# Pooling and convolution mixer, layer norms and routed expert feed-forward

A Trainium2 kernel in raw Bass, and a series of changes to it. Each change is traced through the code, then its result is given.

The kernel takes 512 prompt tokens and 64 sample tokens through an input projection, pooled and convolved mixing, an output projection with a residual and a layer norm, then a router, 32 experts and a second layer norm. It is written with explicit addresses and semaphores: TensorE makes the products and transposes, ScalarE and VectorE empty PSUM and split operands into high and low parts, and GpSimd gathers and scatters rows. The sync queue loads the expert weights that `LOADS` lists into a ring of `EARLY_BLOCKS + 1` blocks, of which the last lies on the bytes of `x_tok`. `HOME` gives the block of a load and `LANDED` the count awaited on that block's `block_loaded` semaphore. `block_free` holds a load until the earlier contents of its block have been used.

## The inputs

The reference program's inputs, by name, type and shape:

~~~text
x_prompt: float32 [1, 512, 1024]
x_sample: float32 [8, 8, 1024]
state_pool: float32 [8, 15, 512]
state_conv: float32 [8, 2, 512]
w_in: float32 [1024, 2048]
w_pool_map: float32 [4, 128, 128]
pool_scale: float32 [512]
conv_w: float32 [3, 512]
w_out: float32 [1024, 1024]
ln1_g: float32 [1024]
ln1_b: float32 [1024]
w_group: float32 [1024, 4]
b_group: float32 [4]
w_expert: float32 [1024, 32]
b_expert: float32 [32]
w1: float32 [32, 1024, 512]
w3: float32 [32, 1024, 512]
w2: float32 [32, 512, 1024]
ln2_g: float32 [1024]
ln2_b: float32 [1024]
~~~

## The kernel

This version passes the check below. Parts that the changes do not touch are left out, as marked.

~~~python
from contextlib import ExitStack
import concourse.bass as bass
from concourse import mybir
F32 = mybir.dt.float32
F32R = mybir.dt.float32r
BF16 = mybir.dt.bfloat16
I32 = mybir.dt.int32
ALU = mybir.AluOpType
ACT = mybir.ActivationFunctionType
AX = mybir.AxisListType
P = 128
D = 1024
KD = D // P
SEQ = 512
NB, NS = 8, 8
T = SEQ + NB * NS
HALF = T // 2
NT = 5
ROWS = [P, P, P, P, NB * NS]
DP = 512
NG = DP // P
HIST, CHIST = 15, 2
PV = HIST + SEQ
VEXT = PV + NB * (HIST + NS)
PU = CHIST + SEQ
UEXT = PU + NB * (CHIST + NS)
VTAIL = HIST * (1 + NB)
UTAIL = CHIST * (1 + NB)
EG, EPG = 4, 8
E = EG * EPG
NR = EG + E
F = 512
KF = F // P
SLOTS = 64
XTILES = (2 * T) // SLOTS
TILES = E + 1 + XTILES
NQ = (T - 1) // SLOTS
ALPHA = 2.0 ** 0.25
EPS = 1e-5
PAIR = 2 * SLOTS
PAIRS = E // 2
EARLY_BLOCKS = 10
YR, ZR = 4, 4
FAR = 8192.0
BLK = KD * F
FH = F // 2
DH = D // 2
KH = KD // 2
B1, B3, BY, BHT = 0, 1, 2, 5
BX, BXT = (3, 6), (4, 7)
SECOND = (4, 6)
SCRATCH = 1024
BASE = SCRATCH + 128
X_AT = BASE
BLOCKS_AT = X_AT + 4 * NT * D
MIX_AT = BLOCKS_AT + 4 * EARLY_BLOCKS * BLK
HOT_AT = MIX_AT + 4 * NT * D
SMALL_AT = HOT_AT + 3 * D
EARLY = 5
SHARED = 8
STAGGERED = E - 2
def order_of_loads():
    loads = []
    for t in range(E + 1):
        loads += [(kind, t) for kind in ("w1", "w3")]
        loads += [("w2", s) for s in ([t - 1] if t < STAGGERED else [t - 1, t] if t == STAGGERED else [t]) if s >= 0]
    return [(kind, t) for kind, t in loads if t != SHARED + 1]
LOADS = order_of_loads()
PLACE = {load: n for n, load in enumerate(LOADS)}
ORDERED = PLACE["w1", EARLY]
HOME = [n % (EARLY_BLOCKS + 1) for n in range(len(LOADS))]
LANDED = [16 * (n // (EARLY_BLOCKS + 1) + 1) for n in range(len(LOADS))]
def place(kind, t):
    n = PLACE[kind, SHARED if t == SHARED + 1 else t]
    return HOME[n], LANDED[n]
MORE = [HOME[n] for n in (-3, -2, -1)]
MORE_LANDED = [16 * HOME.count(b) for b in MORE]
def build(nc, x_prompt, x_sample, state_pool, state_conv, w_in, w_pool_map, pool_scale, conv_w, w_out,
          ln1_g, ln1_b, w_group, b_group, w_expert, b_expert, w1, w3, w2, ln2_g, ln2_b,
          y_prompt, y_sample, pool_prompt, conv_prompt, pool_sample, conv_sample):
    ctx = ExitStack()
    with ctx:
        def sem(name):
            return ctx.enter_context(nc.semaphore(name))
        x1_dram = nc.dram_tensor("x1_rows", (T, D), F32).ap()
        first_dram = nc.dram_tensor("first_outputs", (T, D), F32).ap()
        first_rows = first_dram.rearrange("t (g d) -> (t g) d", g=2)
        prompt_rows = y_prompt[0].rearrange("t (g d) -> (t g) d", g=2)
        sample_rows = y_sample.rearrange("b s (g d) -> (b s g) d", g=2)
        def at(name, offset, *shape, dt=F32):
            return nc.alloc_sbuf_tensor_at(name, [P, *shape], dt, offset=offset)
        x_tok = at("x_tok", X_AT, NT, D)
        eleventh = at("eleventh_block", X_AT, BLK)
        blocks = at("blocks", BLOCKS_AT, EARLY_BLOCKS, BLK)
        here = BLOCKS_AT
        xT = []
        for part in ("high", "low"):
            xT.append(at(f"xT_{part}", here, KD, T, dt=F32R))
            here += 4 * KD * T
        w_part = []
        for part in ("high", "low"):
            w_part.append(at(f"w_in_{part}", here, 2, KD, P, dt=F32R))
            here += 4 * 2 * KD * P
        mix_high = at("mix_high", here, KD, T, dt=F32R)
        wout_part = [[at("w_out_high0", BLOCKS_AT + 4 * 6 * BLK, KD, DP, dt=F32R),
                      at("w_out_low0", BLOCKS_AT + 4 * 7 * BLK, KD, DP, dt=F32R)],
                     [at("w_out_high1", BLOCKS_AT, KD, DP, dt=F32R),
                      at("w_out_low1", BLOCKS_AT + 4 * 8 * BLK, KD, DP, dt=F32R)]]
        mix_low = at("mix_low", MIX_AT, KD, T, dt=F32R)
        mix_part = [mix_high, mix_low]
        io_flat = at("io", MIX_AT, 6 * D)[:, :]
        hot_first = at("hot_first", HOT_AT, 2, NT, SLOTS)
        final_row = at("final_row", HOT_AT + 4 * NT * PAIR, TILES, dt=I32)
        sample_row = at("sample_row", HOT_AT + 4 * NT * PAIR + 224, TILES, dt=I32)
        prev_mem = at("prev", MIX_AT, ZR, DH)
        ln2 = at("ln2", MIX_AT + 4 * (ZR + 2) * DH, 2, DH)
        ye_more = at("ye_more", MIX_AT + 4 * (ZR + 4) * DH, 2, DH)
        xe_odd = at("xe_odd", MIX_AT + 4 * ZR * DH, 2, DH)
        small = [SMALL_AT]
        def sb(name, shape, dt=F32):
            offset, n = small[0], {F32: 4, I32: 4, BF16: 2}[dt]
            for size in shape[1:]:
                n *= size
            small[0] += (n + 31) // 32 * 32
            return nc.alloc_sbuf_tensor_at(name, shape, dt, offset=offset)
        equal_at = small[0]
        equal = sb("equal", [P, 2 * NT, SLOTS])
        token_row = nc.alloc_sbuf_tensor_at("token_row", [P, TILES], I32, offset=equal_at)
        pair_row = nc.alloc_sbuf_tensor_at("pair_row", [P, PAIRS + 1], I32, offset=equal_at + 224)
        silu = nc.alloc_sbuf_tensor_at("silu", [P, FH], F32, offset=equal_at + 1024)[:, :]
        second_row = nc.alloc_sbuf_tensor_at("second_row", [P, 1], I32, offset=equal_at + 384)
        row_idx = [nc.alloc_sbuf_tensor_at(f"row_idx{j}", [P, 2], I32, offset=equal_at + 320 + 32 * j) for j in range(2)]
        ln1 = sb("ln1", [P, 2, D])
        h_rows = sb("h_rows", [P, FH])[:, :]
        hT = sb("hT", [P, 2, P])[:, :, :]
        ye_mem = sb("ye", [P, 2, DH])
        ident = sb("ident", [P, P])
        before_at = small[0]
        before = sb("before", [P, P], BF16)
        order = nc.alloc_sbuf_tensor_at("order", [1, E], I32, offset=before_at)
        ones = sb("ones", [P, P], BF16)
        iota = sb("iota", [P, SLOTS])
        slots = sb("slots", [P, SLOTS], BF16)
        rev = sb("rev", [P, EPG])
        edges = sb("edges", [P, NQ])
        tokval = sb("tokval", [P, NT])
        row_shift = sb("row_shift", [P, 1])
        chan = sb("chan", [P, NG, 4])
        logits = sb("logits", [P, NT, NR])
        stats = sb("stats", [P, 2, 6])
        mv = sb("mv", [P, 2])
        rstd = sb("rstd", [P, NT, 2])
        std = sb("std", [P, 1])
        eps = sb("eps", [P, 2])
        gates = sb("gates", [P, NT, 2])
        first_slot = sb("first_slot", [P, 2 * NT])
        first_row = sb("first_row", [P, TILES], I32)
        slot_gate = sb("slot_gate", [P, TILES])
        slot_first = sb("slot_first", [P, TILES])
        extra = sb("extra", [1, XTILES + 1], I32)
        def block_at(b):
            return eleventh[:, :] if b == EARLY_BLOCKS else blocks[:, b, :]
        def in_block(b):
            return block_at(b).rearrange("p (k f) -> p k f", k=KD)
        def out_block(b):
            return block_at(b).rearrange("p (k d) -> p k d", k=KF)
        ye = [ye_mem[:, u, :] for u in range(2)] + [ye_more[:, u, :] for u in range(2)]
        prev = [prev_mem[:, w, :] for w in range(ZR)]
        ye_flat = ye_mem[:, :, :].rearrange("p a b -> p (a b)")
        w_map = ye_flat[:, 0:NG * P].rearrange("p (g e) -> p g e", g=NG)
        w_router = ye_flat[:, DP:DP + KD * NR].rearrange("p (k c) -> p k c", k=KD)
        far_val = ye_flat[:, 2 * DP - NT:2 * DP]
        b_router = ye_flat[:, DP + KD * NR:DP + KD * NR + NR]
        win_a = blocks[:, 7, :].rearrange("p (k c) -> p k c", k=KD)
        win_b = blocks[:, 8, :].rearrange("p (k c) -> p k c", k=KD)
        area = blocks[:, 5:7, :].rearrange("p a b -> p (a b)")
        vext = [area[:, i * VEXT:(i + 1) * VEXT] for i in range(2)]
        wsum = [area[:, (2 + i) * VEXT:(3 + i) * VEXT] for i in range(2)]
        pooled = area[:, 4 * VEXT:4 * VEXT + T]
        mixT = io_flat[:, 0:2 * NG * T].rearrange("p (j t) -> p j t", j=2 * NG)
        x1T = io_flat[:, NT * D:NT * D + D].rearrange("p (k t) -> p k t", k=KD)
        here = 2 * NG * T
        vtail = io_flat[:, here:here + NG * VTAIL].rearrange("p (j t) -> p j t", j=NG)
        here += NG * VTAIL
        poolT = io_flat[:, here:here + NG * NB * HIST].rearrange("p (j t) -> p j t", j=NG)
        here += NG * NB * HIST
        convT = io_flat[:, here:here + NG * NB * CHIST].rearrange("p (j t) -> p j t", j=NG)
        here += NG * NB * CHIST
        utail = io_flat[:, here:here + NG * UTAIL].rearrange("p (j t) -> p j t", j=NG)
        equal_flat = equal[:, :, :].rearrange("p a c -> p (a c)")
        pool_rows = ln1[:, 0, 0:DP]
        conv_rows = ln1[:, 0, DP:2 * DP]
        chan_rows = ln1[:, 1, 0:DP]
        counts = equal_flat[:, 0:HIST]
        xe = ln1[:, 0, :].rearrange("p (g d) -> p g d", g=2)
        xe_of = [xe, xe_odd[:, :, :]]
        xeT = ln1[:, 1, :].rearrange("p (k s) -> p k s", k=KD)
        def router_memory():
            areas = [[3264, NT * D]]
            def take(*shape):
# ... lines 201 to 207 left out
                if len(shape) > 1:
                    v = v.rearrange(f"p ({' '.join(names)}) -> p {' '.join(names)}",
                                    **dict(zip(names[1:], shape[1:])))
                return v
            return take
        take = router_memory()
        picked = take(NT, 2, E)
# ... lines 215 to 229 left out
        hot_col = io_flat[:, 0:640].rearrange("p (a c) -> p a c", a=10)
        hot_tile = io_flat[:, 640:640 + 10 * TILES].rearrange("p (a c) -> p a c", a=10)
        slot_val = io_flat[:, 1152:1152 + 30 * TILES].rearrange("p (a b c) -> p a b c", a=10, b=3)
        over = io_flat[:, 0:XTILES * E].rearrange("p (a e) -> p a e", a=XTILES)
        over_n = take(XTILES)
        ps = ctx.enter_context(nc.psum_tensor("ps", [P, 8, 512], F32))
# ... lines 236 to 256 left out
        wout_is_high, wout_is_low = sem("wout_is_high"), sem("wout_is_low")
        tail_turned, tail_kept = sem("tail_turned"), sem("tail_kept")
        tail_stored = sem("tail_stored")
        out_done, out_kept = sem("out_done"), sem("out_kept")
        x1_ready, x1_stored = sem("x1_ready"), sem("x1_stored")
# ... lines 262 to 273 left out
        extra_ready, order_ready = sem("extra_ready"), sem("order_ready")
        block_loaded = [sem(f"block_loaded{b}") for b in range(EARLY_BLOCKS + 1)]
        hot_ready = sem("hot_ready")
        fetched = sem("fetched")
# ... lines 278 to 300 left out
        def wait(eng, semaphore, value):
            if not (isinstance(value, int) and value == 0):
                eng.wait_ge(semaphore, value)
        turn_banks = [4, 5, 0, 1, 2, 3, 4, 5, 2, 3]
        def token_rows(tensor_prompt, tensor_sample, j):
            if j < NT - 1:
                return tensor_prompt[0, j * P:(j + 1) * P, :]
            return tensor_sample.rearrange("b s d -> (b s) d")
        @block.sync
        def _(sp):
            win = w_in.rearrange("(p k) c -> p k c", k=KD)
            wout = w_out.rearrange("(j p) d -> p j d", p=P)
            def load_x(j):
                sp.dma_start(x_tok[0:ROWS[j], j, :], token_rows(x_prompt, x_sample, j)).then_inc(x_loaded[j], 16)
            def load_values(c):
                sp.dma_start(win_a[:, :, c * P:(c + 1) * P], win[:, :, c * P:(c + 1) * P]).then_inc(value_loaded[c], 16)
# ... lines 317 to 323 left out
            sp.dma_start(pool_rows[0:NB * HIST, :], state_pool.rearrange("b h c -> (b h) c")).then_inc(rows_loaded, 16)
            sp.dma_start(conv_rows[0:NB * CHIST, :], state_conv.rearrange("b h c -> (b h) c")).then_inc(rows_loaded, 16)
            sp.dma_start(chan_rows[0:3, :], conv_w).then_inc(rows_loaded, 16)
            sp.dma_start(chan_rows[3:4, :], pool_scale.rearrange("(a c) -> a c", a=1)).then_inc(rows_loaded, 16)
            sp.dma_start(w_map[:, :, :], w_pool_map.rearrange("g c e -> c g e")).then_inc(rows_loaded, 16)
            sp.dma_start(win_b, win[:, :, 2 * DP:3 * DP]).then_inc(win_loaded[0], 16)
            sp.dma_start(w_router[:, :, 0:EG], w_group.rearrange("(p k) c -> p k c", k=KD)).then_inc(router_loaded, 16)
            sp.dma_start(w_router[:, :, EG:NR], w_expert.rearrange("(p k) c -> p k c", k=KD)).then_inc(router_loaded, 16)
# ... lines 332 to 336 left out
            def load_in(b, w, e):
                src = w[e] if isinstance(e, int) else w[bass.DynSlice(e, 1)].rearrange("e d f -> (e d) f")
                if isinstance(e, int) and e == 0:
                    sp.dma_start(in_block(b).rearrange("p (g c) f -> p g c f", g=2),
                                 src.rearrange("(g p c) f -> p g c f", g=2, c=KH)).then_inc(block_loaded[b], 16)
                else:
                    sp.dma_start(in_block(b), src.rearrange("(p c) f -> p c f", c=KD)).then_inc(block_loaded[b], 16)
            def load_out(b, e):
                src = w2[e] if isinstance(e, int) else w2[bass.DynSlice(e, 1)].rearrange("e f d -> (e f) d")
                sp.dma_start(out_block(b).rearrange("p (g c) d -> p g c d", g=2),
                             src.rearrange("(g p c) d -> p g c d", g=2, c=KF // 2)).then_inc(block_loaded[b], 16)
            def block_free(n):
                if n == EARLY_BLOCKS:
                    sp.wait_ge(fetched, 1)
                    sp.wait_ge(x1_stored, 16 * NT)
                    return
                kind, t = LOADS[n - EARLY_BLOCKS - 1]
                sp.wait_ge({"w1": h1_done, "w3": h_done, "w2": y_done}[kind], t + 2 if t == SHARED else t + 1)
            chosen = {}
            def expert_of(t):
                p = t if t <= SHARED else t - 1
                if p < EARLY:
                    return p
                if t not in chosen:
                    chosen[t] = sp.value_load(order[0:1, p:p + 1], min_val=0, max_val=E - 1)
                return chosen[t]
            def load(n):
                kind, t = LOADS[n]
                if kind == "w3" and t == E:
                    e = expert_of(t)
                    src = w3[bass.DynSlice(e, 1)].rearrange("e d f -> (e d) f").rearrange("(p c) f -> p c f", c=KD)
                    for g, landed in ((0, block_loaded[HOME[n]]), (1, last_in_loaded)):
                        sp.dma_start(in_block(HOME[n])[:, g * KH:(g + 1) * KH, :],
                                     src[:, g * KH:(g + 1) * KH, :]).then_inc(landed, 16)
                elif kind == "w2" and t == E:
                    e = expert_of(t)
                    src = w2[bass.DynSlice(e, 1)].rearrange("e f d -> (e f) d").rearrange("(g p c) d -> p g c d", g=2, c=KF // 2)
                    for g, landed in ((0, block_loaded[HOME[n]]), (1, last_loaded)):
                        sp.dma_start(out_block(HOME[n])[:, 2 * g:2 * g + 2, :], src[:, g, :, :]).then_inc(landed, 16)
                elif kind == "w2":
                    load_out(HOME[n], expert_of(t))
                else:
                    load_in(HOME[n], {"w1": w1, "w3": w3}[kind], expert_of(t))
            for j in range(NT):
                sp.dma_start(first_dram[j * P:j * P + ROWS[j], :], token_rows(x_prompt, x_sample, j)).then_inc(first_cleared, 16)
            sp.wait_ge(w_low, 4)
            sp.dma_start(win_a, win[:, :, 3 * DP:4 * DP]).then_inc(win_loaded[1], 16)
            load(9)
            sp.wait_ge(w_low, 8)
            sp.dma_start(win_b, win[:, :, DP:2 * DP]).then_inc(win_loaded[2], 16)
            sp.wait_ge(w_low, 12)
            sp.dma_start(win_a, wout[:, :, 0:512]).then_inc(wout_loaded[0], 16)
            sp.wait_ge(w_low, 16)
            sp.dma_start(win_b, wout[:, :, 512:D]).then_inc(wout_loaded[1], 16)
            sp.wait_ge(in_done, 16)
            load(1)
            load(2)
            sp.wait_ge(in_dve, 8)
            sp.wait_ge(utail_kept, NG)
            sp.wait_ge(tail_stored, 64)
            load(5)
            sp.wait_ge(out_done, NT)
            load(6)
            load(7)
            sp.wait_ge(out_done, 2 * NT)
            load(0)
            load(3)
            load(4)
            load(8)
            for n in range(EARLY_BLOCKS, ORDERED):
                block_free(n)
                load(n)
            sp.wait_ge(order_ready, 1)
            sp.wait_ge(table_ready, 1)
            for g in range(2):
                half = slice(g * DH, (g + 1) * DH)
                sp.dma_start(ln2[64 * g:64 * g + 64, 0, :], ln2_g[half].partition_broadcast(SLOTS)).then_inc(ln2_loaded, 16)
                sp.dma_start(ln2[64 * g:64 * g + 64, 1, :], ln2_b[half].partition_broadcast(SLOTS)).then_inc(ln2_loaded, 16)
            for n in range(ORDERED, len(LOADS)):
                block_free(n)
                load(n)
            sp.wait_ge(extra_ready, 1)
            n_more = sp.value_load(extra[0:1, XTILES:XTILES + 1], min_val=1, max_val=XTILES + 1)
            with sp.If(n_more > 1):
                with sp.Fori(1, n_more) as v:
                    sp.wait_ge(y_done, v + E)
                    e = sp.value_load(extra[0:1, bass.DynSlice(v - 1, 1)], min_val=0, max_val=E - 1)
                    load_in(MORE[0], w1, e)
                    load_in(MORE[1], w3, e)
                    load_out(MORE[2], e)
        @block.tensor
        def _(pe):
            x_view = x_tok[:, :, :].rearrange("p j (q k) -> p j k q", k=KD)
            pe.wait_ge(consts_made, 1)
            def turn_x(j):
# ... lines 432 to 474 left out
            def pool_map(g):
                pe.wait_ge(pooled_ready, g + 1)
                if g:
                    pe.wait_ge(map_kept, g)
                else:
                    pe.wait_ge(rows_kept, 2)
                for h in range(2):
# ... lines 482 to 484 left out
            def turn_tail(tail, n):
                for g in range(NG):
                    pe.transpose(ps[0:n, 4, g * P:(g + 1) * P], tail[:, g, 0:n], ident[:, :])
                    mm = pe.transpose(ps[0:NB * n, 5, g * P:(g + 1) * P], tail[:, g, n:n + NB * n], ident[:, :])
                mm.then_inc(tail_turned, 1)
# ... lines 490 to 504 left out
            pe.wait_ge(utail_kept, NG)
            pe.wait_ge(tail_kept, 1)
            turn_tail(utail, CHIST)
            for c in range(13, 16):
                project(c)
# ... lines 510 to 526 left out
            def turn_x1(j):
# ... lines 528 to 531 left out
                else:
                    pe.wait_ge(tail_kept, 2)
                for k in range(KD):
                    mm = pe.transpose(ps[:, 4 + k // 4, (k % 4) * r:(k % 4 + 1) * r], x_view[0:r, j, k, :],
# ... lines 536 to 538 left out
            def keep_warm(products):
                for _ in range(products):
                    pe.matmul(ps[:, 2, 0:P], ident[:, :], ident[:, :], start=True, stop=True)
# ... lines 542 to 592 left out
            def turn_first():
                pe.wait_ge(y_filled, 1)
                v = ye[0].rearrange("p (q c) -> p c q", c=KH)
                for c in range(KH):
                    mm = pe.transpose(ps[:, BXT[0], c * P:(c + 1) * P], v[:, c, :], ident[:, :])
                mm.then_inc(xe_turned, 1)
# ... lines 599 to 614 left out
            def into_hidden(kind, b, loads, seq, i, halfway=None):
                done, bank = (h1_done, B1) if kind == "w1" else (h_done, B3)
                w = in_block(b)
                wait(pe, silu_ready if kind == "w1" else h_ready, seq)
                pe.wait_ge(block_loaded[b], loads)
                for k in range(KD):
# ... lines 621 to 627 left out
            def turn_hidden(seq):
                pe.wait_ge(h_ready, seq + 1)
                wait(pe, hT_ready, seq)
                v = h_rows.rearrange("p (q c) -> p c q", c=2)
                for c in range(2):
                    mm = pe.transpose(ps[:, BHT, c * P:(c + 1) * P], v[:, c, :], ident[:, :])
                mm.then_inc(h_turned, 1)
# ... lines 635 to 673 left out
            def last_half():
                pe.wait_ge(last_loaded, 16)
            def last_in_half():
                pe.wait_ge(last_in_loaded, 16)
            def extra_tile(v):
                s = E + v
                into_hidden("w1", MORE[0], v * 16 + MORE_LANDED[0], s, 0)
                into_hidden("w3", MORE[1], v * 16 + MORE_LANDED[1], s, 0)
                turn_hidden(s)
                down(MORE[2], v * 16 + MORE_LANDED[2], s)
# ... lines 684 to 712 left out
        def _(act):
            def copy(out, in_, **kw):
                return nc.scalar.activation(out, in_, ACT.Copy, **kw)
            def high_of_x(i):
                j, h = i // 2, i % 2
                r = ROWS[j]
                act.wait_ge(x_turned, i + 1)
                copy(xT[0][:, 4 * h:4 * h + 4, j * P:j * P + r],
                     ps[:, turn_banks[i], 0:4 * r].rearrange("p (k t) -> p k t", k=4)).then_inc(xT_high, 1)
            def high_of_w(c):
                part, g = c // NG, c % NG
                if part == 0:
                    act.wait_ge(value_loaded[g], 16)
                elif g == 0:
                    act.wait_ge(win_loaded[part - 1], 16)
                if c >= 2:
                    act.wait_ge(in_done, c - 1)
                copy(w_part[0][:, c % 2, :, :], (win_a, win_b)[part % 2][:, :, g * P:(g + 1) * P]).then_inc(w_high, 1)
            for i in range(6):
                high_of_x(i)
# ... lines 733 to 736 left out
            def keep_values(g):
# ... lines 738 to 741 left out
                b = 2 * (g % 2)
                v = vext[g % 2]
                copy(v[:, HIST:HIST + HALF], ps[:, b, 0:HALF])
                copy(v[:, HIST + HALF:PV], ps[:, b + 1, 0:SEQ - HALF])
                copy(v[:, PV:VEXT].rearrange("p (b t) -> p b t", b=NB)[:, :, HIST:],
                     ps[:, b + 1, SEQ - HALF:HALF].rearrange("p (b t) -> p b t", b=NB)).then_inc(in_act, 1)
            def keep_map(g):
                act.wait_ge(map_done, g + 1)
                nc.scalar.activation(mixT[:, g, 0:HALF], ps[:, 6, 0:HALF], ACT.Identity, scale=chan[:, g, 3:4])
                nc.scalar.activation(mixT[:, g, HALF:T], ps[:, 7, 0:HALF], ACT.Identity,
                                     scale=chan[:, g, 3:4]).then_inc(map_kept, 1)
            def keep_c(g):
                act.wait_ge(in_done, NG + g + 1)
                b = 2 * (g % 2)
                copy(mixT[:, NG + g, 0:HALF], ps[:, b, 0:HALF])
                copy(mixT[:, NG + g, HALF:T], ps[:, b + 1, 0:HALF]).then_inc(in_act, 1)
            keep_values(0)
            high_of_w(2)
# ... lines 760 to 774 left out
            act.wait_ge(tail_turned, 1)
            copy(wsum[0][0:HIST, 0:DP], ps[0:HIST, 4, :])
            copy(wsum[1][0:NB * HIST, 0:DP], ps[0:NB * HIST, 5, :]).then_inc(tail_kept, 1)
            act.wait_ge(tail_kept, 1)
            act.dma_start(pool_prompt[0], wsum[0][0:HIST, 0:DP]).then_inc(tail_stored, 16)
            act.dma_start(pool_sample.rearrange("b h c -> (b h) c"), wsum[1][0:NB * HIST, 0:DP]).then_inc(tail_stored, 16)
            keep_c(2)
            high_of_w(8)
            keep_c(3)
            def high_of_mix(k):
                if k < NG:
                    act.wait_ge(map_kept, k + 1)
                else:
                    act.wait_ge(in_dve, k + 1)
                copy(mix_high[:, k, :], mixT[:, k, :]).then_inc(mix_is_high, 1)
            def high_of_wout(h):
                act.wait_ge(wout_loaded[h], 16)
                if h:
                    act.wait_ge(in_done, 16)
                copy(wout_part[h][0][:, :, :], (win_a, win_b)[h]).then_inc(wout_is_high, 1)
            for k in range(NG):
                high_of_mix(k)
            for c in range(9, 14):
                high_of_w(c)
            high_of_mix(4)
            high_of_w(14)
            high_of_mix(5)
            high_of_w(15)
            high_of_wout(0)
            high_of_mix(6)
            act.wait_ge(tail_turned, 2)
            copy(pooled[0:CHIST, 0:DP], ps[0:CHIST, 4, :])
            copy(vext[0][0:NB * CHIST, 0:DP], ps[0:NB * CHIST, 5, :]).then_inc(tail_kept, 1)
            act.wait_ge(tail_kept, 2)
            act.dma_start(conv_prompt[0], pooled[0:CHIST, 0:DP]).then_inc(tail_stored, 16)
            act.dma_start(conv_sample.rearrange("b h c -> (b h) c"), vext[0][0:NB * CHIST, 0:DP]).then_inc(tail_stored, 16)
            high_of_mix(7)
            high_of_wout(1)
            def keep_x1T(j):
                r = ROWS[j]
                for h in range(2):
                    act.wait_ge(x1_turned, 2 * j + h + 1)
                    if j:
                        act.wait_ge(logits_done, j)
                    copy(x1T[:, 4 * h:4 * h + 4, 0:r],
                         ps[:, 4 + h, 0:4 * r].rearrange("p (k t) -> p k t", k=4)).then_inc(x1T_ready, 1)
            def deviation(n, r, eps_):
                act.wait_ge(var_ready, n + 1)
                nc.scalar.activation(std[0:r, :], mv[0:r, 1:2], ACT.Sqrt, bias=eps_[0:r, :]).then_inc(std_ready, 1)
            act.wait_ge(consts_made, 2)
            act.wait_ge(tile_padded, 1)
            deviation(0, P, eps[:, 0:1])
            for j in range(NT):
                if j + 1 < NT:
                    deviation(j + 1, ROWS[j + 1], eps[:, 0:1])
                act.wait_ge(x1_ready, j + 1)
                act.dma_start(x1_dram[j * P:j * P + ROWS[j], :], x_tok[0:ROWS[j], j, :]).then_inc(x1_stored, 16)
# ... lines 832 to 836 left out
            def silu_of(seq):
                wait(act, h_ready, seq)
                act.wait_ge(h1_done, seq + 1)
                nc.scalar.activation(silu, ps[:, B1, 0:FH], ACT.Silu).then_inc(silu_ready, 1)
            def keep_second_row():
                act.wait_ge(tail_stored, 64)
                copy(second_row[0:SLOTS, :], tokval[0:SLOTS, 0:1], scale=0.0, bias=FAR).then_inc(second_row_ready, 1)
                act.wait_ge(second_indexed, 1)
                copy(second_row[64:P, :], ps[64:P, BY, 0:1], bias=FAR).then_inc(second_row_ready, 1)
            def keep_xeT_first():
                act.wait_ge(xe_turned, 1)
                for h in range(2):
                    last = copy(xeT[:, h * KH:(h + 1) * KH, 0:SLOTS],
                                ps[:, BXT[0], :].rearrange("p (c g s) -> p c g s", c=KH, g=2)[:, :, h, :])
                last.then_inc(xeT_ready, 1)
            def keep_xeT_second():
                act.wait_ge(xe_turned, 2)
                for g in range(2):
                    last = copy(xeT[:, g * KH:(g + 1) * KH, SLOTS:PAIR],
                                ps[:, SECOND[g], :].rearrange("p (c s) -> p c s", c=KH)[:, :, SLOTS:PAIR])
                last.then_inc(xeT_ready, 1)
            def keep_xeT(m):
                for g in range(2):
                    act.wait_ge(xe_turned, 2 * m + g + 1)
                    copy(xeT[:, g * KH:(g + 1) * KH, :],
                         ps[:, BXT[g], :].rearrange("p (c s) -> p c s", c=KH)).then_inc(xeT_ready, 1)
            def fill_first():
                act.wait_ge(fetched, 1)
                copy(ye[0], ps[:, BX[0], :]).then_inc(y_filled, 1)
            def fill_y(u, x, i, t):
                for g in range(2):
                    last = nc.scalar.activation(ye[u][64 * g:64 * g + 64, :], x[64 * i:64 * i + 64, g, :], ACT.Identity,
                                                scale=slot_first[64 * i:64 * i + 64, bass.DynSlice(t, 1)])
                last.then_inc(y_filled, 1)
            def y_free(t):
                if t >= YR:
                    act.wait_ge(first_stored[t % 2], 16 * ((t - YR) // 2 + 1))
                    wait(act, prev_added, t - YR)
            def spread(t):
                act.wait_ge(var_ready, t + NT)
                nc.scalar.activation(std[:, :], rstd[:, 1, 1:2], ACT.Sqrt, bias=eps[:, 1:2]).then_inc(std_ready, 1)
            def fill(m, i):
                act.wait_ge(x_fetched[m % 2], 16 * ((m + 1) // 2))
                y_free(2 * m + i)
                fill_y((2 * m + i) % YR, xe_of[m % 2], i, 2 * m + i)
# ... lines 882 to 919 left out
        def _(pool):
# ... lines 921 to 965 left out
            def rows_at(idx):
                return bass.IndirectOffsetOnAxis(ap=idx, axis=0)
            def store_first(u, idx):
                return g.indirect_dma_start(out=first_rows[:, :], out_offset=rows_at(idx), in_=ye[u], in_offset=None,
                                            bounds_check=last_row, oob_is_err=False)
            def load_prev(w, idx):
                return g.indirect_dma_start(out=prev[w], out_offset=None, in_=first_rows[:, :], in_offset=rows_at(idx),
                                            bounds_check=last_row, oob_is_err=False)
            def send_prompt(w, idx):
                return g.indirect_dma_start(out=prompt_rows[:, :], out_offset=rows_at(idx), in_=prev[w], in_offset=None,
                                            bounds_check=last_prompt_row, oob_is_err=False)
            def send_sample(w, idx):
                return g.indirect_dma_start(out=sample_rows[:, :], out_offset=rows_at(idx), in_=prev[w], in_offset=None,
                                            bounds_check=last_sample_row, oob_is_err=False)
            def fetch(m):
                pool.wait_ge(xe_turned, 2 * m - 2)
                pool.wait_ge(y_filled, 2 * m - 2)
                rows_of(xe_of[m % 2], pair_row[:, m:m + 1]).then_inc(x_fetched[m % 2], 16)
            def rows_of(x, idx):
                return g.indirect_dma_start(out=x.rearrange("p g d -> p (g d)"), out_offset=None, in_=x1_dram[:, :],
                                            in_offset=rows_at(idx), bounds_check=last_token, oob_is_err=False)
            def store(t):
                pool.wait_ge(y_kept, t + 1)
                store_first(t % YR, first_row[:, t:t + 1]).then_inc(more_first if t == E else first_stored[t % 2], 16)
            def load(t):
                w = (t - 1) % ZR
                pool.wait_ge(first_stored[(t - 1) % 2], 16 * ((t - 1) // 2 + 1))
                wait(pool, final_stored[w], 32 * ((t - 1) // ZR))
                load_prev(w, final_row[:, t:t + 1]).then_inc(prev_loaded[w], 16)
            def send(t):
                w = (t - 1) % ZR
                pool.wait_ge(final_ready, t)
                send_prompt(w, final_row[:, t:t + 1]).then_inc(final_stored[w], 16)
                send_sample(w, sample_row[:, t:t + 1]).then_inc(final_stored[w], 16)
            last_row = pool.to_reg(2 * T - 1)
            last_prompt_row = pool.to_reg(2 * SEQ - 1)
# ... lines 1002 to 1037 left out
            with pool.If(n_more > 1):
                store(E)
                with pool.Fori(1, n_more) as v:
                    g.tensor_copy(row_idx[0][:, 0:1], first_row[:, bass.DynSlice(v + E, 1)]).then_inc(index_ready, 1)
                    g.tensor_copy(row_idx[0][:, 1:2], final_row[:, bass.DynSlice(v + E, 1)]).then_inc(index_ready, 1)
                    g.tensor_copy(row_idx[1][:, 0:1], sample_row[:, bass.DynSlice(v + E, 1)]).then_inc(index_ready, 1)
                    g.tensor_copy(row_idx[1][:, 1:2], token_row[:, bass.DynSlice(v + E, 1)]).then_inc(index_ready, 1)
                    pool.wait_ge(index_ready, v * 4)
# ... lines 1046 to 1062 left out
        def _(dve):
# ... lines 1064 to 1066 left out
            def settled(ins):
                steps[0] += 1
                ins.then_inc(step, 1)
                dve.wait_ge(step, steps[0])
# ... lines 1071 to 1078 left out
            def low_of_w(c):
                high, low = [w[:, c % 2, :, :] for w in w_part]
                g = c % NG
                dve.wait_ge(w_high, c + 1)
                v.tensor_tensor(low, (win_a, win_b)[c // NG % 2][:, :, g * P:(g + 1) * P], high,
                                ALU.subtract).then_inc(w_low, 1)
# ... lines 1085 to 1123 left out
            def low_of_mix(k):
                dve.wait_ge(mix_is_high, k + 1)
                v.tensor_tensor(mix_low[:, k, :], mixT[:, k, :], mix_high[:, k, :], ALU.subtract).then_inc(mix_is_low, 1)
            def low_of_wout(h):
                dve.wait_ge(wout_is_high, h + 1)
                v.tensor_tensor(wout_part[h][1][:, :, :], (win_a, win_b)[h], wout_part[h][0][:, :, :],
                                ALU.subtract).then_inc(wout_is_low, 1)
# ... lines 1131 to 1169 left out
            def residual(h, j):
                o, r = h * NT + j, ROWS[j]
                dve.wait_ge(out_done, o + 1)
                x = x_tok[0:r, j, h * 512:(h + 1) * 512]
                return v.scalar_tensor_tensor(x, x, ALPHA, ps[0:r, o % 4, :], ALU.mult, ALU.add)
            def deviation_of(row, r):
                v.bn_stats(stats[0:r, 0, :], row[:, 0:512])
                settled(v.bn_stats(stats[0:r, 1, :], row[:, 512:D]))
                settled(v.bn_aggr(mv[0:r, :], stats[0:r, :, :].rearrange("p a b -> p (a b)")))
                dve.sem_inc(var_ready, 1)
            def scale_of(r, scale):
                deviations[0] += 1
                dve.wait_ge(std_ready, deviations[0])
                settled(v.reciprocal(scale, std[0:r, :]))
# ... lines 1184 to 1193 left out
            def keep_logits(j):
                r = ROWS[j]
                dve.wait_ge(logits_done, j + 1)
                v.tensor_tensor(logits[0:r, j, :], ps[0:r, 6 + j % 2, 0:NR], b_router[0:r, :], ALU.add).then_inc(logits_kept, 1)
# ... lines 1198 to 1242 left out
            A = 2 * NT
            def row(x, n):
                return x.unsqueeze(1).to_broadcast([P, n, x.shape[-1]])
# ... lines 1246 to 1256 left out
            settled(v.tensor_reduce(expert, prod, AX.X, ALU.add))
            dve.wait_ge(tail_stored, 64)
            settled(v.tensor_tensor(product, picked, pos_of.unsqueeze(2).to_broadcast([P, NT, 2, E]), ALU.mult))
            settled(v.tensor_reduce(pos, prod, AX.X, ALU.add))
# ... lines 1261 to 1283 left out
            def swapped(x, one, two):
                v.tensor_scalar(one, x, float(SHARED), shift[0:x.shape[0]], ALU.is_equal, ALU.mult)
                settled(v.tensor_scalar(two, x, busiest[0:x.shape[0]], shift[0:x.shape[0]], ALU.is_equal, ALU.mult))
                settled(v.tensor_tensor(one, one, two, ALU.subtract))
                settled(v.tensor_tensor(one, one, x, ALU.add))
# ... lines 1289 to 1327 left out
            def products(seq):
                dve.wait_ge(silu_ready, seq + 1)
                dve.wait_ge(h_done, seq + 1)
                v.scalar_tensor_tensor(h_rows, silu, slot_gate[:, bass.DynSlice(seq, 1)], ps[:, B3, 0:FH],
                                       ALU.mult, ALU.mult).then_inc(h_ready, 1)
            def keep_hT(seq):
                dve.wait_ge(h_turned, seq + 1)
                v.tensor_copy(hT, ps[:, BHT, 0:2 * P].rearrange("p (c s) -> p c s", c=2)).then_inc(hT_ready, 1)
            def add_y(u, seq):
                dve.wait_ge(y_filled, seq + 1)
                dve.wait_ge(y_done, seq + 1)
                v.tensor_tensor(ye[u], ye[u], ps[:, BY, :], ALU.add).then_inc(y_kept, 1)
            own, other, both_of, gap = mv[:, :], rstd[:, 0, :], rstd[:, 1, :], rstd[:, 2, :]
            def finish(t, u, w, in_order, between=None):
                dve.wait_ge(y_kept, t + 1)
                in_order(v.tensor_tensor(prev[w], prev[w], ye[u], ALU.add))
                dve.sem_inc(prev_added, 1)
                norm2(t, w, in_order, between)
# ... lines 1346 to 1362 left out
            def final(t, between=None):
                w = (t - 1) % ZR
                dve.wait_ge(prev_loaded[w], 16 * ((t - 1) // ZR + 1))
                if t == 1:
                    dve.wait_ge(ln2_loaded, 64)
                finish(t, t % YR, w, settled, between)
# ... lines 1369 to 1385 left out
            settled(v.tensor_tensor(none, line, again, ALU.is_equal))
            v.tensor_copy(final_row[:, :], far)
            settled(v.tensor_scalar(line, line, 2.0, row_shift[:, :], ALU.mult, ALU.add))
            settled(v.scalar_tensor_tensor(first_row[:, :], none, FAR, line, ALU.mult, ALU.add))
            settled(v.tensor_scalar(none, far, float(2 * SEQ), FAR, ALU.is_lt, ALU.mult))
            settled(v.scalar_tensor_tensor(sample_row[:, :], far, -float(2 * SEQ), none, ALU.add, ALU.add))
            keep_hT(0)
            settled(v.tensor_tensor(over[0:1], upto[0:1].unsqueeze(1).to_broadcast([1, XTILES, E]),
# ... lines 1394 to 1419 left out
            n_more = dve.value_load(extra[0:1, XTILES:XTILES + 1], min_val=1, max_val=XTILES + 1)
            with dve.If(n_more > 1):
                with dve.Fori(1, n_more) as i:
                    products(i + E)
                    keep_hT(i + E)
                    add_y(1, i + E)
                    dve.wait_ge(more_loaded, i * 16)
                    count = [0]
                    def in_order(ins):
                        count[0] += 1
                        ins.then_inc(more_step, 1)
                        dve.wait_ge(more_step, i * 8 + (count[0] - 8))
                        dve.sem_inc(more_seen, 1)
                    finish(i + E, 1, 0, in_order)
_INS = ["x_prompt", "x_sample", "state_pool", "state_conv", "w_in", "w_pool_map", "pool_scale", "conv_w", "w_out",
        "ln1_g", "ln1_b", "w_group", "b_group", "w_expert", "b_expert", "w1", "w3", "w2", "ln2_g", "ln2_b"]
_OUTS = [(1, SEQ, D), (NB, NS, D), (1, HIST, DP), (1, CHIST, DP), (NB, HIST, DP), (NB, CHIST, DP)]
def kernel(**inputs):
    import numpy as np
    import concourse.bacc as bacc
    from concourse.bass_utils import run_bass_kernel_spmd
    nc = bacc.Bacc("TRN2", target_bir_lowering=False, num_devices=1, dynamic_dma_scratch_size=SCRATCH)
    arrays, args = {}, []
    for name in _INS:
        a = np.ascontiguousarray(inputs[name])
        arrays[f"in_{name}"] = a
        args.append(nc.dram_tensor(f"in_{name}", a.shape, mybir.dt.from_np(a.dtype), kind="ExternalInput").ap())
    for i, shape in enumerate(_OUTS):
        args.append(nc.dram_tensor(f"out_{i}", shape, F32, kind="ExternalOutput").ap())
    build(nc, *args)
    r = run_bass_kernel_spmd(nc, [arrays], core_ids=[0])
    return tuple(r.results[0][f"out_{i}"] for i in range(len(_OUTS)))
~~~

## The check

Each version is built for the chip and then run in the instruction-level simulator with its race detector on. The run must end, and the outputs must be finite and agree with the reference within bounds. A version can fail by a data race (a PSUM bank conflict among them), a semaphore race, a deadlock, NaN or inf, wrong values, a read of memory that it has not written, or a refusal by the build. The simulator fills memory that was never written with NaN and refuses most reads of bytes that still belong to an earlier tile.

## Change 1, to the kernel above

~~~diff
--- before.py
+++ after.py
@@ -39,7 +39,7 @@
 EPS = 1e-5
 PAIR = 2 * SLOTS
 PAIRS = E // 2
-EARLY_BLOCKS = 10
+EARLY_BLOCKS = 9
 YR, ZR = 4, 4
 FAR = 8192.0
 BLK = KD * F
@@ -49,13 +49,12 @@
 B1, B3, BY, BHT = 0, 1, 2, 5
 BX, BXT = (3, 6), (4, 7)
 SECOND = (4, 6)
-SCRATCH = 1024
-BASE = SCRATCH + 128
+BASE = 16512
 X_AT = BASE
 BLOCKS_AT = X_AT + 4 * NT * D
-MIX_AT = BLOCKS_AT + 4 * EARLY_BLOCKS * BLK
+MIX_AT = BLOCKS_AT + 4 * 9 * BLK
 HOT_AT = MIX_AT + 4 * NT * D
-SMALL_AT = HOT_AT + 3 * D
+SMALL_AT = HOT_AT + 4 * D
 EARLY = 5
 SHARED = 8
 STAGGERED = E - 2
@@ -90,8 +89,8 @@
         def at(name, offset, *shape, dt=F32):
             return nc.alloc_sbuf_tensor_at(name, [P, *shape], dt, offset=offset)
         x_tok = at("x_tok", X_AT, NT, D)
-        eleventh = at("eleventh_block", X_AT, BLK)
-        blocks = at("blocks", BLOCKS_AT, EARLY_BLOCKS, BLK)
+        tenth = at("tenth_block", X_AT, BLK)
+        blocks = at("blocks", BLOCKS_AT, 9, BLK)
         here = BLOCKS_AT
         xT = []
         for part in ("high", "low"):
@@ -110,8 +109,9 @@
         mix_part = [mix_high, mix_low]
         io_flat = at("io", MIX_AT, 6 * D)[:, :]
         hot_first = at("hot_first", HOT_AT, 2, NT, SLOTS)
-        final_row = at("final_row", HOT_AT + 4 * NT * PAIR, TILES, dt=I32)
-        sample_row = at("sample_row", HOT_AT + 4 * NT * PAIR + 224, TILES, dt=I32)
+        silu = at("silu", HOT_AT + 4 * NT * PAIR, FH)[:, :]
+        final_row = at("final_row", HOT_AT + 4 * NT * PAIR + 4 * FH, TILES, dt=I32)
+        sample_row = at("sample_row", HOT_AT + 4 * NT * PAIR + 4 * FH + 224, TILES, dt=I32)
         prev_mem = at("prev", MIX_AT, ZR, DH)
         ln2 = at("ln2", MIX_AT + 4 * (ZR + 2) * DH, 2, DH)
         ye_more = at("ye_more", MIX_AT + 4 * (ZR + 4) * DH, 2, DH)
@@ -127,7 +127,6 @@
         equal = sb("equal", [P, 2 * NT, SLOTS])
         token_row = nc.alloc_sbuf_tensor_at("token_row", [P, TILES], I32, offset=equal_at)
         pair_row = nc.alloc_sbuf_tensor_at("pair_row", [P, PAIRS + 1], I32, offset=equal_at + 224)
-        silu = nc.alloc_sbuf_tensor_at("silu", [P, FH], F32, offset=equal_at + 1024)[:, :]
         second_row = nc.alloc_sbuf_tensor_at("second_row", [P, 1], I32, offset=equal_at + 384)
         row_idx = [nc.alloc_sbuf_tensor_at(f"row_idx{j}", [P, 2], I32, offset=equal_at + 320 + 32 * j) for j in range(2)]
         ln1 = sb("ln1", [P, 2, D])
@@ -159,7 +158,7 @@
         slot_first = sb("slot_first", [P, TILES])
         extra = sb("extra", [1, XTILES + 1], I32)
         def block_at(b):
-            return eleventh[:, :] if b == EARLY_BLOCKS else blocks[:, b, :]
+            return tenth[:, :] if b == EARLY_BLOCKS else blocks[:, b, :]
         def in_block(b):
             return block_at(b).rearrange("p (k f) -> p k f", k=KD)
         def out_block(b):
@@ -381,7 +380,6 @@
                 sp.dma_start(first_dram[j * P:j * P + ROWS[j], :], token_rows(x_prompt, x_sample, j)).then_inc(first_cleared, 16)
             sp.wait_ge(w_low, 4)
             sp.dma_start(win_a, win[:, :, 3 * DP:4 * DP]).then_inc(win_loaded[1], 16)
-            load(9)
             sp.wait_ge(w_low, 8)
             sp.dma_start(win_b, win[:, :, DP:2 * DP]).then_inc(win_loaded[2], 16)
             sp.wait_ge(w_low, 12)
@@ -804,10 +802,10 @@
             high_of_mix(6)
             act.wait_ge(tail_turned, 2)
             copy(pooled[0:CHIST, 0:DP], ps[0:CHIST, 4, :])
-            copy(vext[0][0:NB * CHIST, 0:DP], ps[0:NB * CHIST, 5, :]).then_inc(tail_kept, 1)
+            copy(equal_flat[0:NB * CHIST, 0:DP], ps[0:NB * CHIST, 5, :]).then_inc(tail_kept, 1)
             act.wait_ge(tail_kept, 2)
             act.dma_start(conv_prompt[0], pooled[0:CHIST, 0:DP]).then_inc(tail_stored, 16)
-            act.dma_start(conv_sample.rearrange("b h c -> (b h) c"), vext[0][0:NB * CHIST, 0:DP]).then_inc(tail_stored, 16)
+            act.dma_start(conv_sample.rearrange("b h c -> (b h) c"), equal_flat[0:NB * CHIST, 0:DP]).then_inc(tail_stored, 16)
             high_of_mix(7)
             high_of_wout(1)
             def keep_x1T(j):
@@ -1438,7 +1436,7 @@
     import numpy as np
     import concourse.bacc as bacc
     from concourse.bass_utils import run_bass_kernel_spmd
-    nc = bacc.Bacc("TRN2", target_bir_lowering=False, num_devices=1, dynamic_dma_scratch_size=SCRATCH)
+    nc = bacc.Bacc("TRN2", target_bir_lowering=False, num_devices=1)
     arrays, args = {}, []
     for name in _INS:
         a = np.ascontiguousarray(inputs[name])
~~~

The change gives one weight block's space to the default DMA scratch, drops the early `load(9)`, moves `silu`, `final_row` and `sample_row`, and stages the `conv_sample` rows in `equal_flat`. Two things are to be checked: whether `equal_flat` has no other live use from that copy until its store has landed, and whether load 9 is issued exactly once, after the last use of `x_tok`.

ScalarE writes `equal_flat[0:16, 0:512]`. `x1T` is the last 1024 floats of `io_flat` and ends 4096 bytes past `HOT_AT`, exactly where `SMALL_AT` now puts `equal`. `counts`, the first 15 columns, belongs to the pooling. ScalarE passes `high_of_mix(3)` before the copy, which waits for `map_kept` at 4, and `pool_map(g)` waits for `pooled_ready` at g + 1, so all four groups are pooled. Afterwards `tail_stored` reaches 64 only with all four stores; `keep_second_row`, and VectorE ahead of the product for `pos`, wait for 64. `silu` has left `equal` for bytes 2560 to 3583 past `HOT_AT`, inside `x1T`; `silu_of` waits for `h1_done`, whose first product takes rows that the routing has picked, so the router is done with `x1T`. `sample_row` ends at 4012 of 4096. `BASE` at 16512 leaves 128 bytes and the 16 KiB that the Trainium skill's SBUF page gives for the DMA scratch.

The explicit loads are 0 to 8, and `range(EARLY_BLOCKS, ORDERED)` covers 9 to 13, so load 9 goes out once. `block_free(9)` waits for `x1_stored` at 80, all five stores of `x_tok`, and for `fetched`, on which `fill_first` empties TensorE's product. The Trainium skill's TensorE page says matmuls complete in program order, so the earlier transposes of `x_tok` are finished too.

Verdict: it passes the check.

Result: the version passed the check.

## Change 2, on top of change 1

~~~diff
--- before.py
+++ after.py
@@ -802,10 +802,10 @@
             high_of_mix(6)
             act.wait_ge(tail_turned, 2)
             copy(pooled[0:CHIST, 0:DP], ps[0:CHIST, 4, :])
-            copy(equal_flat[0:NB * CHIST, 0:DP], ps[0:NB * CHIST, 5, :]).then_inc(tail_kept, 1)
+            copy(vext[0][0:NB * CHIST, 0:DP], ps[0:NB * CHIST, 5, :]).then_inc(tail_kept, 1)
             act.wait_ge(tail_kept, 2)
             act.dma_start(conv_prompt[0], pooled[0:CHIST, 0:DP]).then_inc(tail_stored, 16)
-            act.dma_start(conv_sample.rearrange("b h c -> (b h) c"), equal_flat[0:NB * CHIST, 0:DP]).then_inc(tail_stored, 16)
+            act.dma_start(conv_sample.rearrange("b h c -> (b h) c"), vext[0][0:NB * CHIST, 0:DP]).then_inc(tail_stored, 16)
             high_of_mix(7)
             high_of_wout(1)
             def keep_x1T(j):
~~~

The change stages the `conv_sample` rows in `vext[0]` instead of `equal_flat`, for both the copy out of PSUM and the store. Two things are to be checked: whether every earlier access to those bytes of `vext[0]` is ordered before the copy, and whether `load(5)`, which fills the same block, is held by `tail_stored` until the store has read them.

`vext[0]` is `area[:, 0:711]`, and the copy takes 512 columns of 16 partitions there. `keep_values(g)` fills `vext[g % 2]`, so groups 0 and 2 wrote it, on ScalarE itself. ScalarE has passed `high_of_mix(3)` by the copy, which needs `map_kept` at 4, and `pool_map(g)` waited for `pooled_ready` at g + 1, so the pooling has read all four groups. `high_of_mix(6)` also stands before the copy and waits for `in_dve` at 7. `tail_turned` at 2 needs `utail_kept` at 4 and `tail_kept` at 1. The other staging areas, `wsum` from column 1422 and `pooled` from column 2844, are disjoint from these 512 columns.

`area` begins at block 5, and `HOME[5]` is 5, so `load(5)` overwrites the staged rows. Sync waits before it for `in_dve` at 8, `utail_kept` at 4 and `tail_stored` at 64. Four stores add 16 each, so 64 needs every one. The Trainium skill's DMA page says the full increment means that the data has landed, so the rows have been read. The store itself waits for `tail_kept` at 2.

Verdict: it passes the check.

Result: the version passed the check.

## Change 3, to the kernel above

~~~diff
--- before.py
+++ after.py
@@ -381,7 +381,6 @@
                 sp.dma_start(first_dram[j * P:j * P + ROWS[j], :], token_rows(x_prompt, x_sample, j)).then_inc(first_cleared, 16)
             sp.wait_ge(w_low, 4)
             sp.dma_start(win_a, win[:, :, 3 * DP:4 * DP]).then_inc(win_loaded[1], 16)
-            load(9)
             sp.wait_ge(w_low, 8)
             sp.dma_start(win_b, win[:, :, DP:2 * DP]).then_inc(win_loaded[2], 16)
             sp.wait_ge(w_low, 12)
@@ -403,10 +402,13 @@
             load(3)
             load(4)
             load(8)
-            for n in range(EARLY_BLOCKS, ORDERED):
+            for n in range(EARLY_BLOCKS, EARLY_BLOCKS + 2):
                 block_free(n)
                 load(n)
             sp.wait_ge(order_ready, 1)
+            for n in range(EARLY_BLOCKS + 2, EARLY_BLOCKS + 4):
+                block_free(n)
+                load(n)
             sp.wait_ge(table_ready, 1)
             for g in range(2):
                 half = slice(g * DH, (g + 1) * DH)
~~~

The change removes the early `load(9)` and splits the loop of loads before `ORDERED`, so that the wait on `order_ready` comes before its last two loads. Two things are to be checked: whether `order_ready` can be reached without loads 12 and 13, and whether every index of `LOADS` is still loaded, so that each wait on `block_loaded` can be met.

Loads 12 and 13 are `("w3", 4)` and `("w2", 3)`, weights of tiles 4 and 3. `order` is routing data, which `expert_of` reads only from position 5 on. Loads 0 to 8, 10 and 11, all ahead of the wait on `order_ready`, hold the whole of tiles 0 to 2. As far as the printed lines show, the moved wait starts no circle with the two loads behind it.

The explicit loads are now 1, 2, 5, 6, 7, 0, 3, 4 and 8. The two loops cover 10, 11 and 12, 13, and the last starts at `ORDERED` = 14. Index 9, `("w3", 3)`, is never loaded. Its place is block 9 with count 16, so for tile 3 `into_hidden` stops at `pe.wait_ge(block_loaded[b], loads)` with the semaphore at 0.

The next load with home 9 is 20, as 20 % 11 = 9. `block_free(20)` looks up `LOADS[9]`, `("w3", 3)`, and waits for `h_done` at 4. TensorE has raised `h_done` for tiles 0 to 2 only, to 3, and the fourth increment is the stopped product. Sync and TensorE wait for each other.

Verdict: it deadlocks.

Result: the version deadlocked.

~~~text
DeadlockException: Deadlock detected!
simulate(): machine quiescent with 43 timeline(s) still parked — deadlock:
  core 0 I-212: parked on SemWait { wait: SyncWait { sync_type: semaphore, id: 184, ant_name: Some("h_done"), wait_mode: sem_ge_imm, wait_value: Some(4), wait_reg: None }, receive_overhead_ns: 0 }
  core 0 I-2302: parked on DeviceAcquire { device: Engine { engine: PE, component: WAIT_STAGE }, role: OTHER, parts: DeviceParts { mask: 65535, mode: 0 } }
  core 0 I-2302: parked on SemWait { wait: SyncWait { sync_type: semaphore, id: 177, ant_name: Some("block_loaded9"), wait_mode: sem_ge_imm, wait_value: Some(16), wait_reg: None }, receive_overhead_ns: 29 }
  core 0 I-2303: parked on DeviceAcquire { device: Engine { engine: PE, component: WAIT_STAGE }, role: OTHER, parts: DeviceParts { mask: 65535, mode: 0 } }
[cut]
~~~
